# A change to a kernel

A Trainium2 kernel in raw Bass. Each change is traced through the code before it is run; then its result is given, and at the end why.

## The inputs

From the reference program:

~~~python
D_MODEL = 1024
BATCH = 1
SEQ = 512
DEPTH = 2
N_MIXERS = 2
N_META = 16
EXPAND = 2
E_POOL = EXPAND * D_MODEL
POOL_WINDOWS = (2, 4, 8, 16)
N_POOL_GROUPS = len(POOL_WINDOWS)
POOL_GROUP_DIM = E_POOL // N_POOL_GROUPS
E_HGRN = EXPAND * D_MODEL
HGRN_HEAD_DIM = 128
N_HGRN_HEADS = E_HGRN // HGRN_HEAD_DIM
CHUNK = 64
PAD_FRONT = (-N_META) % CHUNK
N_POOL_LAYERS = (DEPTH + 1) // 2
N_HGRN_LAYERS = DEPTH // 2
EPS = 1e-6
N_Q_HEADS = 8
N_KV_HEADS = 2
HEAD_DIM = 64
ATTN_WIDTH = N_Q_HEADS * HEAD_DIM
KV_WIDTH = N_KV_HEADS * HEAD_DIM
WINDOW = 128
ATTN_BLOCK = 128
GMLP_GROUPS = 4
GMLP_GROUP_DIM = 128
GMLP_WIDTH = GMLP_GROUPS * GMLP_GROUP_DIM
CHUNK_2 = 128
SPLITS = (ATTN_WIDTH, KV_WIDTH, KV_WIDTH, ATTN_WIDTH,
          GMLP_WIDTH, GMLP_WIDTH, GMLP_WIDTH, D_MODEL, D_MODEL)
IN_WIDTH = sum(SPLITS)
ALPHA = (2 * DEPTH) ** 0.25
BETA = (8 * DEPTH) ** -0.25
LN_EPS = 1e-5
_drawn_inputs = setup_inputs
def setup_inputs(seed=0):
    out = dict(first_inputs(seed))
    for name, value in second_inputs(seed + 1).items():
        if name != "x":
            out[name + "_2"] = value
    return out
def setup_inputs(seed=0):
    import zlib
    import numpy as np
    out = dict(_drawn_inputs(seed))
    spreads = {}
    factors = {'b_in_2': 8.0,
     'attn_sinks_2': 200.0,
     'gmlp_ln_g_2': 53.878,
     'gmlp_ln_b_2': 50.789,
     'w_spatial_2': 3.029,
     'b_spatial_2': 53.983,
     'b_out_2': 2.807,
     'w_branch_attn_2': 4.01}
    for name, (base, spread) in spreads.items():
        noise = np.random.default_rng([zlib.crc32(name.encode()), seed]).standard_normal(out[name].shape)
        drawn = base * np.exp(spread * noise) if base else spread * noise
        out[name] = __import__('jax').numpy.asarray(drawn.astype(out[name].dtype))
    for name, factor in factors.items():
        out[name] = (out[name] * factor).astype(out[name].dtype)
    return out
~~~

## The kernel

This version passes the check below. Parts that the changes do not touch are left out, as marked.

~~~python
from contextlib import ExitStack
import concourse.bass as bass
from concourse import mybir
F32 = mybir.dt.float32
F32R = mybir.dt.float32r
I32 = mybir.dt.int32
ALU = mybir.AluOpType
ACT = mybir.ActivationFunctionType
AX_X = mybir.AxisListType.X
P = 128
D = 1024
KT = D // P
META = 16
SEQ = 512
# ... lines 15 to 21 left out
CH = SEQ // P
# ... lines 23 to 90 left out
def program(nc, a, out):
    with ExitStack() as ctx:
        def sb(name, shape, dt=F32, where=ctx):
            return where.enter_context(nc.sbuf_tensor(name, shape, dt))
        def sem(name):
            return ctx.enter_context(nc.semaphore(name))
        acc = [ctx.enter_context(nc.psum_tensor(f"acc{s}", [P, 2, 512], F32)) for s in range(2)]
        aux = ctx.enter_context(nc.psum_tensor("aux", [P, 2, 512], F32))
        aux2 = ctx.enter_context(nc.psum_tensor("aux2", [P, 2, 512], F32))
# ... lines 100 to 116 left out
        ident = sb("ident", [P, P])
# ... lines 118 to 121 left out
        sq = [sqs[:, s, :] for s in range(2)]
        rstd = sb("rstd", [P, T])
        xns = sb("xns", [P, 2, T])
        xn = [xns[:, s, :] for s in range(2)]
# ... lines 126 to 151 left out
        with ExitStack() as in_b:
            fb, kb, gb = [], [], []
            q_second = sb("q_second", [P, 3, SEQ], where=in_b)
            for p in range(2):
                if p:
                    q_first = sb("q_first", [P, 3, SEQ], where=in_b)
                for bufs, name, w in ((fb, "fb", T), (kb, "kb", T), (gb, "gb", SEQ)):
# ... lines 159 to 163 left out
                    bufs.append([sb(f"{name}{p}{x}", [P, w], where=in_b) for x in range(2)])
# ... lines 165 to 179 left out
            kt = [sq[x][:, 0:SEQ - P].rearrange("p (c d) -> p c d", c=CH - 1) for x in range(2)]
            ktm = [sb(f"ktm{x}", [P, P], where=in_b) for x in range(2)]
            st = [sb(f"st{x}", [P, CH, P], where=in_b) for x in range(2)]
            og = [sq[x][:, 0:SEQ] for x in range(2)]
# ... lines 184 to 198 left out
        sinks = sb("sinks", [P, 8], where=in_c)
# ... lines 200 to 205 left out
        sb("y_place", [P, PAD_C], where=in_c)
        with ExitStack() as before_g:
            ws = sb("ws", [P, 4, P], where=before_g)
# ... lines 209 to 215 stand in the diff
            qs_a = sb("qs_a", [P, 4, SEQ], F32R, where=made_from)
            za = sb("za", [P, 4, SEQ], where=made_from)
            ug = sb("ug", [P, 4, SEQ], where=made_from)
            zg = sb("zg", [P, 4, SEQ], where=made_from)
        yah = sb("yah", [P, 4, SEQ], F32R, where=in_c)
        yal = sb("yal", [P, 4, SEQ], F32R, where=in_c)
        ygh = sb("ygh", [P, 4, SEQ], F32R, where=in_c)
        ygl = sb("ygl", [P, 4, SEQ], F32R, where=in_c)
        with ExitStack() as before_m:
            kf = sb("kf", [P, SEQ], where=before_m)
            vf = sb("vf", [P, SEQ], where=before_m)
# ... lines 227 to 238 stand in the diff
        junk = sqs[:, :, :].rearrange("p s t -> p (s t)")[:, 0:D]
        def tokens_only(x):
            return x[:, :, :].rearrange("p k t -> p (k t)")[:, META:META + KT * SEQ].rearrange("p (k t) -> p k t", k=KT)
# ... lines 242 to 253 left out
        c_landed, mask_landed = sem("c_landed"), sem("mask_landed")
# ... lines 255 to 277 left out
        lc_landed, ws_full, ws_ready = sem("lc_landed"), sem("ws_full"), sem("ws_ready")
        sigc_ready = sem("sigc_ready")
        qs_high, qs_low = sem("qs_high"), sem("qs_low")
        kc_high, kc_low = sem("kc_high"), sem("kc_low")
        vn_step = sem("vn_step")
# ... lines 283 to 289 stand in the diff
        mix_full, yg_step = sem("mix_full"), sem("yg_step")
        yghi_ready, yglo_ready = sem("yghi_ready"), sem("yglo_ready")
        m_ready, mhi_ready, mlo_ready = sem("m_ready"), sem("mhi_ready"), sem("mlo_ready")
# ... lines 293 to 302 left out
        def wait_apart(eng, name, *waits):
            for s, v in waits:
                eng.wait_ge(s, v)
            eng.sem_inc(passed[name], 1)
# ... lines 307 to 314 left out
        def split_hi(act, kind, m, landed, freed):
            act.wait_ge(raw_landed[(m // 2) % RAW], landed)
            if freed is not None:
                act.wait_ge(lin_done, freed)
            act.activation(piece(whi, kind, m), raw_view(kind, m), ACT.Copy).then_inc(hi_ready, 1)
        def split_lo(dve, kind, m, before):
            dve.wait_ge(hi_ready, before + m + 1)
            dve.tensor_tensor(piece(wlo, kind, m), raw_view(kind, m), piece(whi, kind, m),
                              ALU.subtract).then_inc(lo_ready, 1)
        def products(pe, dst, stat, mov, first, last):
            pe.matmul(dst, stat[0], mov[0], start=first, stop=False)
            pe.matmul(dst, stat[0], mov[1], start=False, stop=False)
            return pe.matmul(dst, stat[1], mov[0], start=False, stop=last)
        def unit(pe, slot, kind, m, half, K, rhs, tokens, k_wait=None, mid=None, late=None):
            hi, lo = piece(whi, kind, m), piece(wlo, kind, m)
            cols = slice(128 * half, 128 * half + 128)
            parts = [(0, 0 if rhs is of_xc else META, SEQ)] if tokens == SEQ else [(0, 0, TH), (1, TH, TH)]
            for n, (bank, t0, w) in enumerate(parts):
                for k in range(K):
                    if n == 0 and k_wait is not None:
# ... lines 335 to 337 left out
                    if mid is not None and k == K // 2 - 1 and tokens == SEQ:
                        mid()
                    if late is not None and n == 1 and k == K // 2 - 1:
                        late()
                if mid is not None and n == 0 and tokens == T:
# ... lines 343 to 350 left out
        def weighted_hi(act, v, k, wcol):
            act.activation(xhi[:, k, :], h[:, k, :], ACT.Copy, scale=vec1[:, wcol + k:wcol + k + 1])\
               .then_inc(xhi_ready, 1)
        def weighted_lo(dve, v, k, wcol):
            dve.wait_ge(xhi_ready, 8 * v + k + 1)
            dve.scalar_tensor_tensor(out=xlo[:, k, :], in0=h[:, k, :], scalar=vec1[:, wcol + k:wcol + k + 1],
                                     in1=xhi[:, k, :], op0=ALU.mult, op1=ALU.subtract).then_inc(xlo_ready, 1)
# ... lines 358 to 421 left out
        def first_products(pe, par, x):
            l0 = first_at(par, x)
            both = qall[x][:, l0:l0 + 2, :]
            for c, n in [(c, n) for c in range(CH) for n in range(4)]:
                rows = slice(32 * n, 32 * n + 32)
# ... lines 427 to 430 left out
        def level_products(pe, level, par, x):
# ... lines 432 to 437 left out
            for c, n in [(c, n) for c in range(CH) for n in range(4)] if level <= MASKED else []:
                rows = slice(32 * n, 32 * n + 32)
# ... lines 440 to 516 left out
        def b_vector_step(dve, s, pair, par, z=(zhib, zlob)):
            def scores_read(level, x):
# ... lines 519 to 532 left out
                elif level > MASKED:
                    for n in range(64 // m):
                        rows = slice(2 * m * n, 2 * m * n + m)
# ... lines 536 to 576 left out
            elif s == S_KV:
                for x in range(2):
# ... lines 579 to 583 left out
                    dve.tensor_copy(st[x][:, 0, :], aux2[:, x, 0:P]).then_inc(st_ready, 1)
# ... lines 585 to 596 left out
            elif s == S_ON:
                for x in range(2):
# ... lines 599 to 604 left out
                    if par:
                        done = dve.scalar_tensor_tensor(out=og[x][:, :], in0=aux2[:, x, :], scalar=weight,
                                                        in1=gb[par][x][:, :], op0=ALU.mult, op1=ALU.mult)
                    for q in range(0 if par else 4):
                        rows = turned_rows[:, SEQ * x + P * q:SEQ * x + P * q + P].rearrange("p (c i) -> p c i", c=CH)
                        done = dve.scalar_tensor_tensor(out=by_chunks(og[x][:, :])[:, :, q, :], in0=rows, scalar=weight,
# ... lines 611 to 613 left out
                for x in range(2):
                    dve.wait_ge(zbhi_ready, 2 * pair + x + 1)
                    at = 2 * par + x
                    dve.tensor_tensor(z[1][:, at, :], og[x][:, :], z[0][:, at, :], ALU.subtract)\
                       .then_inc(zblo_ready, 1)
        def outputs_blocks(dve, pair):
            for x in range(2):
                dve.wait_ge(on_ready, 1 + 2 * pair + x + 1)
                dve.transpose(st[x].rearrange("p c d -> p (c d)").rearrange("p (b c i) -> p c b i", b=4, c=CH),
                              by_chunks(xn[x][:, 0:SEQ])).then_inc(ot_blocks, 1)
        def b_scalar_step(act, s, pair, par, z=(zhib, zlob)):
            if 1 <= s < GROUPS:
                g = s - 1
                m = 2 ** (2 * g + 1)
                for x in range(2):
                    act.wait_ge(q_step, q_after(pair, 2 * g + 1, x))
                    act.activation(first_halves(q_of(2 * g + 3, par, x), m), first_halves(q_of(2 * g + 2, par, x), m),
                                   ACT.Copy).then_inc(q_copied, 1)
                lo = 0 if m < META else META
                for x in range(2):
                    act.wait_ge(k_step, k_after(pair, 2 * g + 1, x))
                    act.activation(second_halves(k_of(2 * g + 3, par, x)[:, lo:T], m),
                                   second_halves(k_of(2 * g + 2, par, x)[:, lo:T], m), ACT.Copy)\
                       .then_inc(k_copied, 1)
            elif s == S_KT:
                for x in range(2):
                    act.wait_ge(kt_full, 2 * pair + x + 1)
                    act.activation(kt[x][:, :, :], aux[:, x, 0:3 * P].rearrange("p (c d) -> p c d", c=3),
                                   ACT.Copy).then_inc(kt_ready, 1)
                    act.activation(ktm[x][0:META, :], aux[0:META, x, 3 * P:4 * P], ACT.Copy).then_inc(kt_ready, 1)
            elif s == S_O:
                for x in range(2):
                    act.wait_ge(o_full, 2 * pair + x + 1)
                    for c in range(CH):
                        done = act.activation(sq[x][:, P * c:P * c + P], aux[:, x, P * c:P * c + P],
# ... lines 649 to 653 left out
                for x in range(2):
                    for c in range(CH):
                        r = CH * x + c
                        done = act.activation(xn[x][:, P * c:P * c + P], aux[:, x, P * c:P * c + P], ACT.Copy,
                                              scale=om[:, 24 + r:25 + r])
                    done.then_inc(on_ready, 1)
            elif s == S_ON:
                for x in range(2):
                    act.wait_ge(zb_ready, 1 + 2 * pair + x + 1)
                    act.activation(z[0][:, 2 * par + x, :], og[x][:, :], ACT.Copy).then_inc(zbhi_ready, 1)
        def pair_units(i, part):
            if part == "first":
# ... lines 666 to 670 left out
        def pair_half(part, i):
            if part == "first":
                return UB // 2
            if part == "last":
                return U7 // 2
            return UB // 2 + (4 if part == "odd" else 8) + (B_STEPS // 2) * i
# ... lines 677 to 682 stand in the diff
        for entry in C_PLAN:
            stage, index, kind, m, half, u = entry
            if kind == "vg":
# ... lines 686 to 701 left out
        def c_slots():
            att = 0
            order = []
            for entry in C_PLAN:
                stage, index, kind, m, half, u = entry
# ... lines 707 to 718 stand in the diff
                        side.append(("mix", index))
                    order.append((entry, q, side))
            return order
# ... lines 722 to 744 left out
        def _(sp):
            def const(dst, src):
                sp.dma_start(dst, src).then_inc(const_landed, 16)
            def x_part(rows, cols, landed):
                sp.dma_start(xt[:, rows.start // P:rows.stop // P, cols],
                             a["x"][0][rows, cols].rearrange("(c p) n -> p c n", p=P)).then_inc(landed, 16)
# ... lines 751 to 754 left out
            sp.dma_start(ident[:, :], a["c_ident"]).then_inc(first_landed, 16)
# ... lines 756 to 837 left out
            for i in range(DEPTH):
# ... lines 839 to 855 left out
                for n, (kind, src) in enumerate(chunks):
                    N = C_PIECES // 2 * i + n
                    if n == len(chunks) - 2:
                        sp.wait_ge(yalo_ready, 4 * i + 4)
# ... lines 860 to 872 left out
        def _(pool):
# ... lines 874 to 877 left out
            for k in range(1, KT):
# ... lines 879 to 881 left out
                pool.tensor_tensor(xn[0], sq[0] if k == 1 else xn[0], sq[k % 2], ALU.add).then_inc(sq_summed, 1)
# ... lines 883 to 919 left out
            pool.dma_start(nd[:, :], a["c_nd"]).then_inc(c_landed, 16)
            pool.dma_start(causal[:, :], a["c_causal"]).then_inc(c_landed, 16)
# ... lines 922 to 925 left out
        def _(pe):
# ... lines 927 to 940 left out
            def first_rows():
                pe.wait_ge(first_landed, 32)
                pe.transpose(acc[0][:, 0, NW0:FNW], rows1[NW0:FNW, :], ident[NW0:FNW, NW0:FNW]).then_inc(vec_full, 1)
# ... lines 944 to 948 left out
            def vectors():
                pe.wait_ge(const_landed, 16 * 6)
                pe.wait_ge(rstd_first, 2)
                pe.transpose(aux2[:, 0, 0:N_V1], rows1[:, :], ident[0:N_V1, 0:N_V1]).then_inc(vec_full, 1)
                pe.transpose(aux2[:, 1, 0:N_V2], rows2[:, :], ident[0:N_V2, 0:N_V2]).then_inc(vec_full, 1)
# ... lines 954 to 1063 left out
            def b_pair(i, part, process):
                pair, u0, p0 = pair_units(i, part)
                slot = 0
                def side():
# ... lines 1068 to 1071 left out
                for j, (what, x) in enumerate(PAIR_UNITS):
                    pe.wait_ge(acc_done[x], pair_half(part, i) + j // 2)
                    pe.wait_ge(lo_ready, p0 + j + 1 + CREDIT)
                    first = part == "first" and j == 0
                    unit(pe, x, "k8", j, 0, KT, of_x, T if what in "fi" else SEQ,
                         (lambda k: pe.wait_ge(xlo_ready, KT + k + 1)) if first else None, side,
# ... lines 1078 to 1086 left out
            b_pair(None, "first", None)
# ... lines 1088 to 1096 left out
            def g2_part(c, j):
# ... lines 1098 to 1100 left out
                for n in range(4):
                    pe.matmul(dst[:, P * n:P * n + P], h[:, 4 * j + n, META + P * c:META + P * c + P],
                              ident[:, :], start=(n == 0), stop=False, is_transpose=True)
# ... lines 1104 to 1116 left out
            def g3_part(dst, c, j, tiles, first, last):
                for k in tiles:
# ... lines 1119 to 1123 left out
                    mm = products(pe, dst[:, j, :], (zh[:, P * c:P * c + P], zl[:, P * c:P * c + P]),
                                  (hi[:, k % 2, :], lo[:, k % 2, :]), first and k == tiles[0],
# ... lines 1126 to 1140 left out
            def turn(b, c):
                pe.wait_ge(x_ready, 4 * b + c + 1)
                pe.wait_ge(xtlo_ready, 4 * b + c)
                dst = aux2
                for k in range(KT):
                    mm = pe.transpose(dst[:, k // 4, P * (k % 4):P * (k % 4) + P],
                                      xr[:, c, P * k:P * k + P], ident[:, :])
# ... lines 1148 to 1160 left out
            for j in range(2):
                g3_part(acc[1], 3, j, (0, 1, 2, 3), True, True)
                if j == 0:
# ... lines 1164 to 1172 stand in the diff
                        for x in range(2):
# ... lines 1174 to 1187 stand in the diff
                    lo = 0 if b else P
                    keys = slice(P * (b - 1) + lo, P * (b + 1))
                    for x in range(2):
                        q = qs[2 * p + x][:, P * b:P * b + P]
# ... lines 1192 to 1207 stand in the diff
                    for c in range(CH):
                        mm = pe.transpose(aux2[:, 0, P * c:P * c + P], vf[:, P * c:P * c + P], ident[:, :])
                    mm.then_inc(vtc_full, 1)
                elif what == "ws":
                    pe.wait_ge(lc_landed, 96 * i + 96)
                    for g in range(4):
# ... lines 1214 to 1221 stand in the diff
                    pe.wait_ge(yg_step, 1 + 12 * i + max(3 * n - 2, 0))
                    for c in range(CH):
                        mm = pe.matmul(aux[:, 1, P * c:P * c + P], vn[:, c, P * n:P * n + P], wst[:, n, :],
# ... lines 1225 to 1271 left out
            def wo_second(i, c):
                if c >= 2:
                    pe.wait_ge(y1_ready, 4 * i + c - 1)
                if i == DEPTH - 1 and c == CH - 1:
                    for dst, cols in ((aux[:, 1, 0:LAST], slice(0, LAST)), (aux2[:, 0, 0:512 - LAST], slice(LAST, 512))):
# ... lines 1277 to 1300 left out
            for i in range(DEPTH):
# ... lines 1302 to 1306 left out
                for (stage, index, kind, m, half, u), q, side in C_ORDER:
# ... lines 1308 to 1323 left out
                    else:
                        k_wait = None
                        if stage in ("bra", "brg"):
                            y, ready = ((yah, yal), yalo_ready) if stage == "bra" else ((ygh, ygl), yglo_ready)
# ... lines 1328 to 1333 left out
                    for what, n in side:
                        side_tensor(i, what, n)
                wo_first(i)
                for c in range(CH):
# ... lines 1338 to 1344 stand in the diff
            act.dma_start(mt[:, :], a["meta_tokens"]).then_inc(meta_landed, 16)
            act.dma_start(raw[0][:, 0:512].rearrange("p (k n) -> p k n", n=256), w_in_a[:, 0:2, 0:256])\
               .then_inc(first_half, 16)
            act.dma_start(xt[:, 0:2, 2 * P:4 * P], a["x"][0][0:2 * P, 2 * P:4 * P].rearrange("(c p) n -> p c n", p=P))\
               .then_inc(x_landed[1], 16)
            def row_squares(half, tiles):
                cols = slice(4 * P * half, 4 * P * half + 4 * P)
                act.wait_ge(x_landed[2 * half + 1], 16 if half else 32)
                for c in tiles:
                    if half and c < 2:
                        act.wait_ge(sx_ready, c + 1)
                    place = xsq[:, c, :] if c < 2 else (xn if half else sq)[c - 2][:, 0:4 * P]
                    act.activation(place, xt[:, c, cols], ACT.Square, accum_out=ss[:, c, half:half + 1])\
                       .then_inc(sx_ready, 1)
            def x_high(k):
                act.wait_ge(xt_turned, k + 1)
                act.activation(xhi[:, k, META:T], x_turned(k), ACT.Copy,
                               scale=vec1[:, NW0 + k:NW0 + k + 1]).then_inc(xhi_ready, 1)
            def half_hi(m):
                act.activation(piece(whi, "k8", m)[:, 0:4, :], raw_view("k8", m)[:, 0:4, :], ACT.Copy)\
                   .then_inc(half_high, 1)
            def rest_hi(m):
                act.activation(piece(whi, "k8", m)[:, 4:KT, :], raw_view("k8", m)[:, 4:KT, :], ACT.Copy)\
# ... lines 1368 to 1374 left out
            act.activation(xhi[:, :, 0:META], meta_w, ACT.Copy).then_inc(meta_high, 1)
# ... lines 1376 to 1398 left out
            act.activation(rstd[:, META:T], aux2[:, 0, :], ACT.Copy).then_inc(rstd_first, 1)
            act.activation(rstd[:, 0:META], aux2[:, 1, 0:META], ACT.Copy).then_inc(rstd_first, 1)
# ... lines 1401 to 1407 left out
            def u_hi(G, n):
                act.wait_ge(win_step, 1 + WIN_AT[G] + (G + 3) * (n + 1))
                act.activation(uhi[:, n, :], pu[n % 2][:, :], ACT.Copy).then_inc(uhi_ready, 1)
            for i in range(A_ITERS):
                for u, (gg, stage, n, kind, m, half) in enumerate(A_PLAN):
# ... lines 1413 to 1422 left out
                    if stage == "grp":
                        act.wait_ge(acc_done[slot], UA // 2 + (A_UNITS // 2) * i + u // 2 + 1)
                        act.activation(zhia[:, n, :], pz[slot][:, :], ACT.Copy).then_inc(zahi_ready, 1)
# ... lines 1426 to 1430 left out
                    if stage == "out" and G == NG - 1:
# ... lines 1432 to 1435 left out
                        act.activation(sq[n % 2][:, :], h[:, n, :], ACT.Square).then_inc(sq_ready, 1)
# ... lines 1437 to 1439 left out
            def b_pair(i, part, process, after):
# ... lines 1441 to 1443 left out
                def side():
# ... lines 1445 to 1513 left out
            def last_norm_scalar():
                pair = 2 * NG - 1
                for x in range(2):
                    act.wait_ge(o_full, 2 * pair + x + 1)
                    for c in range(CH):
                        done = act.activation(sq[x][:, P * c:P * c + P], aux[:, x, P * c:P * c + P],
# ... lines 1520 to 1525 left out
                for c in range(CH):
                    done = act.activation(xn[1][:, P * c:P * c + P], aux[:, 1, P * c:P * c + P], ACT.Copy,
                                          scale=om[:, 24 + CH + c:25 + CH + c])
                done.then_inc(on_second, 1)
            for s in range(STEPS):
# ... lines 1531 to 1534 left out
                if s in (1, 2):
                    c = 1 + s
                    act.wait_ge(ht_full, c - 1)
                    act.activation(xr[:, c, :].rearrange("p (j n) -> p j n", j=2), acc[c % 2][:, :, :],
                                   ACT.Copy).then_inc(acc_done[c % 2], 1)
# ... lines 1540 to 1551 left out
            def turned_hi(b, c):
                act.wait_ge(xt_full, 4 * b + c + 1)
                src = aux2
                act.activation(xch[:, :, P * c:P * c + P],
                               src[:, :, :].rearrange("p j (k t) -> p (j k) t", t=P), ACT.Copy)\
# ... lines 1557 to 1579 left out
            deviation(0, 3)
            c_split_hi(3)
            turned_hi(0, 2)
# ... lines 1583 to 1612 stand in the diff
                act.wait_ge(lin_done, c_base(i))
                act.dma_start(brow[:, :], a["b_out_2"][i:i + 1, :].to_broadcast([P, D])).then_inc(brow_landed, 16)
                def rows(dst, src):
                    act.dma_start(dst, src).then_inc(lc_landed, 16)
                def row(name, w):
                    return a[name][i:i + 1, :].to_broadcast([P, w])
                rows(ws[:, :, :], a["w_spatial_2"].rearrange("l g t s -> t (l g) s")[:, 4 * i:4 * i + 4, :])
                rows(bvg[:, :], a["b_in_2"][i:i + 1, P * COL2["vg"]:P * COL2["vg"] + 512]
                     .to_broadcast([P, 512]))
                rows(gvg[:, :], row("gmlp_ln_g_2", 512))
                rows(bevg[:, :], row("gmlp_ln_b_2", 512))
                rows(bsp[:, :, :].rearrange("p g t -> p (g t)"),
                     a["b_spatial_2"].rearrange("l g t -> l (g t)")[i:i + 1, :].to_broadcast([P, 512]))
                rows(sinks[:, :], row("attn_sinks_2", 8))
                for (stage, index, kind, m, half, u), q, side in C_ORDER:
# ... lines 1628 to 1633 left out
                    if stage == "q":
# ... lines 1635 to 1639 left out
                        for x in range(2):
                            own = slice(HD * x, HD * x + HD)
                            act.activation(qs[2 * n + x][own, :], qf[n % 2][own, :], ACT.Copy).then_inc(qs_high, 1)
                    elif stage in ("k", "v"):
                        act.activation((kf if stage == "k" else vf)[:, :], psum, ACT.Identity, bias=b)\
                           .then_inc(acc_done[slot], 1)
                        if stage == "k":
                            act.wait_ge(acc_done[slot], c_done(i, u))
                            for kv in range(2):
                                for x in range(2):
                                    act.activation(kch[kv][HD * x:HD * x + HD, :],
                                                   kf[HD * kv:HD * kv + HD, :], ACT.Copy).then_inc(kc_high, 1)
                    elif stage in ("za", "zg"):
                        act.activation(sgc[slot][:, :], psum, ACT.Sigmoid, bias=b).then_inc(sigc_ready, 1)
                    elif stage == "u":
                        act.activation(ug[:, n, :], psum, ACT.Gelu, bias=b).then_inc(acc_done[slot], 1)
                    elif stage in ("ga", "gg"):
# ... lines 1657 to 1667 left out
                    for what, s in side:
                        if what == "att":
                            att_scalar(i, s, vn_gelu if stage == "vg" and q == 3 else None)
                        elif what == "vtc":
                            act.wait_ge(vtc_full, i + 1)
                            act.activation(vtc[:, :, :], aux2[:, 0, :].rearrange("p (c d) -> p c d", c=CH),
                                           ACT.Copy).then_inc(vtc_ready, 1)
                        elif what == "mix":
                            act.wait_ge(yg_step, 1 + 12 * i + 3 * s + 3)
                            act.activation(ygh[:, s, :], xn[s % 2][:, 0:SEQ], ACT.Copy).then_inc(yghi_ready, 1)
# ... lines 1678 to 1680 left out
                    if stage == "brg":
                        act.wait_ge(m_ready, 8 * i + index + 1)
                        act.activation(mhi[:, index, :], gac[:, n, :], ACT.Copy).then_inc(mhi_ready, 1)
# ... lines 1684 to 1708 left out
        def _(dve):
            for counted in (zb_ready, asc_ready, ya_ready, yg_step, k_ready, win_step,
                            qg_ready, qg_ready):
                dve.sem_inc(counted, 1)
            dve.sem_inc(lo_ready, CREDIT)
# ... lines 1714 to 1723 left out
            def x_low(k):
                dve.wait_ge(xhi_ready, k + 1)
                dve.scalar_tensor_tensor(out=xlo[:, k, META:T], in0=x_turned(k),
                                         scalar=vec1[:, NW0 + k:NW0 + k + 1], in1=xhi[:, k, META:T],
                                         op0=ALU.mult, op1=ALU.subtract).then_inc(xlo_ready, 1)
            def half_lo(m):
                dve.wait_ge(half_high, m + 1)
                dve.tensor_tensor(piece(wlo, "k8", m)[:, 0:4, :], raw_view("k8", m)[:, 0:4, :],
                                  piece(whi, "k8", m)[:, 0:4, :], ALU.subtract).then_inc(half_low, 1)
            def rest_lo(m):
                dve.wait_ge(hi_ready, m + 1)
                dve.tensor_tensor(piece(wlo, "k8", m)[:, 4:KT, :], raw_view("k8", m)[:, 4:KT, :],
                                  piece(whi, "k8", m)[:, 4:KT, :], ALU.subtract).then_inc(lo_ready, 1)
            x_low(0)
            dve.wait_ge(meta_high, 1)
            dve.tensor_tensor(xlo[:, :, 0:META], meta_w, xhi[:, :, 0:META], ALU.subtract).then_inc(meta_high, 1)
# ... lines 1740 to 1773 left out
            def bounds_first():
# ... lines 1775 to 1781 left out
                dve.tensor_tensor(lbt[:, 1, :], l0, lbt[:, 0, :], ALU.subtract).then_inc(lb_step, 1)
                dve.tensor_tensor(lbt[:, 2, :], l1, lbt[:, 0, :], ALU.subtract).then_inc(lb_step, 1)
            def bounds_last():
# ... lines 1785 to 1794 left out
                dve.tensor_tensor(lb[:, :], lbt[:, 2, :], lbt[:, 0, :], ALU.subtract).then_inc(lb_step, 1)
# ... lines 1796 to 1811 left out
            for i in range(A_ITERS):
                for u, (gg, stage, n, kind, m, half) in enumerate(A_PLAN):
# ... lines 1814 to 1883 left out
                    if i == 0 and u == 4:
                        dve.wait_ge(vec_full, 3)
                        dve.tensor_copy(vec1[:, FNW:N_V1], aux2[:, 0, FNW:N_V1]).then_inc(vec_ready, 1)
                        dve.tensor_copy(vec2[:, :], aux2[:, 1, 0:N_V2]).then_inc(vec_ready, 1)
# ... lines 1888 to 1891 left out
            def b_pair(i, part, process, after, hold=False):
# ... lines 1893 to 1895 left out
                def side():
# ... lines 1897 to 1957 left out
            def split_lo_at(p0, m, kind):
                dve.wait_ge(hi_ready, p0 + m + 1)
                dve.tensor_tensor(piece(wlo, kind, m), raw_view(kind, m), piece(whi, kind, m),
                                  ALU.subtract).then_inc(lo_ready, 1)
# ... lines 1962 to 2010 left out
            def turned_lo(b, c):
                dve.wait_ge(xthi_ready, 4 * b + c + 1)
                src = aux2
                dve.tensor_tensor(xcl[:, :, P * c:P * c + P],
                                  src[:, :, :].rearrange("p j (k t) -> p (j k) t", t=P),
                                  xch[:, :, P * c:P * c + P], ALU.subtract).then_inc(xtlo_ready, 1)
# ... lines 2017 to 2081 left out
            def y_second(i, c, held=False):
# ... lines 2083 to 2090 left out
                if i == DEPTH - 1 and c == CH - 1:
                    for half in range(2):
                        cols = slice(512 * half, 512 * half + 512)
                        dve.scalar_tensor_tensor(out=xr[:, c, cols], in0=xr[:, c, cols], scalar=lnst[:, c, 12:13],
                                                 in1=lng[:, cols], op0=ALU.subtract, op1=ALU.mult)\
# ... lines 2096 to 2102 left out
                dve.scalar_tensor_tensor(out=xr[:, c, :], in0=xr[:, c, :], scalar=lnst[:, c, 12:13], in1=lng,
                                         op0=ALU.subtract, op1=ALU.mult).then_inc(xg_ready, 1)
# ... lines 2105 to 2127 left out
            def q_low(i, n):
                for x in range(2):
# ... lines 2130 to 2132 left out
                    dve.tensor_tensor(head[other, :], qf[n % 2][own, :], head[own, :], ALU.subtract)\
                       .then_inc(qs_low, 1)
            def k_low(i):
                dve.wait_ge(kc_high, 4 * i + 4)
                for kv in range(2):
                    own = slice(HD * kv, HD * kv + HD)
                    for x in range(2):
                        dve.tensor_tensor(kcl[kv][HD * x:HD * x + HD, :], kf[own, :], kch[kv][own, :],
                                          ALU.subtract).then_inc(kc_low, 1)
            def att_vector(i, s):
                base = 16 * i
                if 1 <= s < len(ATT) + 1:
                    t = s - 1
                    lo, z = (0 if ATT[t][1] else P), t % 2
                    dve.wait_ge(aexp, 2 * (base + t) + 2)
                    dve.reciprocal(sm[z][:, 2, :], sm[z][:, 1, :]).then_inc(aprob, 1)
                    dve.wait_ge(aprob, 3 * (base + t) + 1)
                    for x in range(2):
                        dve.tensor_scalar(pr[z][:, x, lo:2 * P], pr[z][:, x, lo:2 * P], sm[z][:, 2, x:x + 1], None,
                                          ALU.mult).then_inc(aprob, 1)
                if s < len(ATT):
                    p, b = ATT[s]
                    lo, z = (0 if b else P), s % 2
                    if b < 2:
                        dve.tensor_copy(sc[z][:, :, 2 * P:2 * P + 1], sinks[:, 2 * p:2 * p + 2].unsqueeze(2))\
                           .then_inc(sink_ready, 1)
                    dve.wait_ge(asc_full, base + s + 1)
                    for x in range(2):
                        dve.scalar_tensor_tensor(out=sc[z][:, x, lo:2 * P], in0=nd[:, lo:], scalar=SLOPES[2 * p + x],
                                                 in1=aux[:, x, lo:2 * P],
                                                 op0=ALU.mult, op1=ALU.add).then_inc(asc_ready, 1)
# ... lines 2164 to 2180 stand in the diff
                dve.wait_ge(mix_full, 4 * i + g + 1)
                dve.tensor_tensor(y.rearrange("p (c t) -> p c t", c=CH),
                                  aux[:, 1, :].rearrange("p (c t) -> p c t", c=CH),
# ... lines 2184 to 2189 left out
                dve.tensor_tensor(ygl[:, g, :], y, ygh[:, g, :], ALU.subtract).then_inc(yglo_ready, 1)
# ... lines 2191 to 2204 left out
            def vg_affine(i, c):
# ... lines 2206 to 2208 left out
                dve.scalar_tensor_tensor(out=v, in0=v, scalar=vgst[:, c, 6:7], in1=gvg[:, :],
                                         op0=ALU.subtract, op1=ALU.mult).then_inc(vgn, 1)
# ... lines 2211 to 2213 left out
            def merged_low(i, index):
                dve.wait_ge(mhi_ready, 8 * i + index + 1)
                dve.tensor_tensor(mlo[:, index, :], gac[:, index % 4, :], mhi[:, index, :], ALU.subtract)\
# ... lines 2217 to 2222 left out
            for i in range(DEPTH):
                for (stage, index, kind, m, half, u), q, side in C_ORDER:
# ... lines 2225 to 2227 left out
                    if stage in ("za", "zg"):
                        dve.wait_ge(sigc_ready, 8 * i + (4 if stage == "zg" else 0) + n + 1)
                        dve.scalar_tensor_tensor(out=(za if stage == "za" else zg)[:, n, :], in0=psum,
# ... lines 2231 to 2233 left out
                    elif stage == "vg" and q == 3:
                        dve.wait_ge(lin_done, step)
                        dve.wait_ge(lc_landed, 96 * i + 96)
# ... lines 2237 to 2239 left out
                    elif stage == "bra":
                        dve.wait_ge(lin_done, step)
                        dve.tensor_tensor(gac[:, n, :], psum, gac[:, n, :], ALU.mult).then_inc(acc_done[slot], 1)
                    elif stage == "ga" and index == 4:
                        merged_low(i, 3)
                    elif stage == "brg":
# ... lines 2246 to 2250 left out
                    elif stage in ("k", "v"):
# ... lines 2252 to 2255 left out
                    for what, s in side:
# ... lines 2257 to 2269 left out
                    for what, s in side:
                        if what == "att":
                            att_vector_out(i, s)
                        elif what == "ws":
                            dve.wait_ge(c_landed, 32)
                            dve.wait_ge(ws_full, i + 1)
                            dve.tensor_tensor(wst[:, :, :], aux2[:, 1, :].rearrange("p (g t) -> p g t", g=4),
                                              causal[:, None, :].to_broadcast([P, 4, P]), ALU.mult)\
                               .then_inc(ws_ready, 1)
# ... lines 2279 to 2351 left out
~~~

## The check

Each version is built for the chip and then run in the instruction-level simulator with its race detector on. The run must end, and the outputs must be finite and agree with the reference within bounds. A version can fail by a data race, a semaphore race, a deadlock, NaN or inf, wrong values, a read of memory that it has not written, or a refusal by the build. The simulator fills memory that was never written with NaN and refuses most reads of bytes that still belong to an earlier tile.

## Change 1, to the kernel above

~~~diff
--- before.py
+++ after.py
@@ -209,7 +209,7 @@
             qs_b = sb("qs_b", [P, 4, SEQ], F32R, where=before_g)
             with ExitStack() as in_rows:
                 brow = sb("brow", [P, D], where=in_rows)
-            pt_more = [sb(f"pt{s}", [P, 4, P], where=before_g) for s in (2, 3)]
+            pt_second = sb("pt_second", [P, 2, 4, 4, 32], where=before_g)
         gac = sb("gac", [P, 4, SEQ], where=in_c)
         ggc = sb("ggc", [P, 4, SEQ], where=in_c)
         with ExitStack() as made_from:
@@ -227,12 +227,15 @@
             vtc = sb("vtc", [P, CH, P], where=before_m)
             sc = [sb(f"sc{s}", [P, 2, 2 * P + 1], where=before_m) for s in range(2)]
             pr = [sb(f"pr{s}", [P, 2, 2 * P + 1], where=before_m) for s in range(2)]
-            pt = [sb(f"pt{s}", [P, 4, P], where=before_m) for s in range(2)] + pt_more
+            pt_first = sb("pt_first", [P, 2, 4, 4, 32], where=before_m)
+            pt_pairs = [pt_first, pt_second]
+            pt = [pt_pairs[t // 2][:, t % 2, :, :, :] for t in range(4)]
             sgc = [xn[0][:, 0:SEQ], rstd[:, 0:SEQ]]
         with ExitStack() as after_m:
             mlo = sb("mlo", [P, KT, SEQ], F32R, where=after_m)
         in_c.close()
         qs = [(qs_a, qs_b)[n // 4][:, n % 4, :] for n in range(8)]
+        pb = [rows[:, 0:SEQ].rearrange("p (b n j) -> p b n j", b=4, n=4) for rows in (sq[1], xn[1], kf)]
         qf = [s[:, :, :].rearrange("p x k -> p (x k)")[:, 0:SEQ] for s in sc]
         lng = sqs[:, :, :].rearrange("p s t -> p (s t)")[:, 0:D]
         lnb = xns[:, :, :].rearrange("p s t -> p (s t)")[:, 0:D]
@@ -283,7 +286,9 @@
         vtc_full, vtc_ready = sem("vtc_full"), sem("vtc_ready")
         asc_full, asc_ready, arow = sem("asc_full"), sem("asc_ready"), sem("arow")
         aexp, aprob, sink_ready = sem("aexp"), sem("aprob"), sem("sink_ready")
-        apt_full, apt_ready, ao_full = sem("apt_full"), sem("apt_ready"), sem("ao_full")
+        pb_ready, pb_sent = sem("pb_ready"), [sem(f"pb_sent{n}") for n in range(3)]
+        pt_landed = sem("pt_landed")
+        ao_full = sem("ao_full")
         ya_ready, yahi_ready, yalo_ready = sem("ya_ready"), sem("yahi_ready"), sem("yalo_ready")
         vgb_ready, vgg_ready, vgn, vgr_ready = (sem("vgb_ready"), sem("vgg_ready"), sem("vgn"),
                                                 sem("vgr_ready"))
@@ -677,6 +682,9 @@
         def c_base(i):
             return LC + C_STEPS * i
         ATT = [(p, b) for p in range(4) for b in range(CH)]
+        VALUES_AT = {10: 0, 14: 1, 17: 2, 19: 3}
+        BACK_AT = {4: 0, 6: 1, 10: 2, 11: 3, 14: 4, 15: 5, 17: 6, 18: 7}
+        p_turn = nc.dram_tensor("p_turn", (32, len(ATT), 4, SEQ), F32).ap()
         STEP_OF = {}
         FREED = {}
         n_steps = 0
@@ -707,12 +715,13 @@
                 for q in range(4 if kind == "vg" else 1):
                     side = []
                     if stage == "za" and index == 0:
-                        side.append(("vtc", 0))
-                        side.append(("ws", 0))
+                        pass
                     elif att < len(ATT) and stage in ("za", "u", "vg", "zg", "ga", "gg"):
                         side.append(("att", att))
+                        if att == 6:
+                            side += [("vtc", 0), ("ws", 0)]
                         att += 1
-                    elif att < len(ATT) + 3 and att >= len(ATT):
+                    elif att <= max(VALUES_AT) and att >= len(ATT):
                         side.append(("att", att))
                         att += 1
                     if stage in ("gg",) and index < 4:
@@ -1164,9 +1173,10 @@
                     turn(0, 1)
             def att_tensor(i, s):
                 base = 16 * i
-                for t in range(s - 6, s - 2) if s >= 6 and s % 4 == 2 else ():
+                for t in range(4 * VALUES_AT[s], 4 * VALUES_AT[s] + 4) if s in VALUES_AT else ():
                     p, b = ATT[t]
-                    pe.wait_ge(apt_ready, 1 + base + t + 1)
+                    if b == 0:
+                        pe.wait_ge(pt_landed, 32 * (base + t + 4))
                     if b == 0:
                         pe.wait_ge(ya_ready, 1 + 4 * i + p)
                     for kb_ in range(0 if b else 1, 2):
@@ -1174,14 +1184,13 @@
                             kv = (2 * p + x) // 4
                             mm = pe.matmul(aux2[HD * x:HD * x + HD, 1, P * b:P * b + P],
                                            vtc[:, b - 1 + kb_, HD * kv:HD * kv + HD],
-                                           pt[t % 4][:, 2 * x + kb_, :],
+                                           pt[t % 4][:, :, 2 * x + kb_, :],
                                            start=(kb_ == (0 if b else 1)), stop=(kb_ == 1))
                     mm.then_inc(ao_full, 1)
                 if s < len(ATT):
                     p, b = ATT[s]
                     if s == 0:
                         pe.wait_ge(kc_low, 4 * i + 4)
-                        pe.wait_ge(ws_ready, i + 1)
                     if b == 0:
                         pe.wait_ge(qs_low, 8 * i + 2 * p + 2)
                     pe.wait_ge(asc_ready, 1 + 2 * (base + s))
@@ -1192,16 +1201,6 @@
                         pe.matmul(aux[:, x, lo:2 * P], q, kch[p // 2][:, keys], start=True, stop=False)
                         mm = pe.matmul(aux[:, x, lo:2 * P], q, kcl[p // 2][:, keys], start=False, stop=True)
                     mm.then_inc(asc_full, 1)
-                if 2 <= s < len(ATT) + 2:
-                    t = s - 2
-                    b = ATT[t][1]
-                    pe.wait_ge(aprob, 3 * (base + t) + 3)
-                    pe.wait_ge(apt_ready, 1 + base + t)
-                    for x in range(2):
-                        for kb_ in range(0 if b else 1, 2):
-                            mm = pe.transpose(aux2[:, 0, P * (2 * x + kb_):P * (2 * x + kb_ + 1)],
-                                              pr[t % 2][:, x, P * kb_:P * kb_ + P], ident[:, :])
-                    mm.then_inc(apt_full, 1)
             def side_tensor(i, what, n):
                 if what == "vtc":
                     pe.wait_ge(acc_done[1], c_done(i, 5))
@@ -1214,8 +1213,9 @@
                         mm = pe.transpose(aux2[:, 1, P * g:P * g + P], ws[:, g, :], ident[:, :])
                     mm.then_inc(ws_full, 1)
                 elif what == "att":
-                    if n == 0:
+                    if n == min(VALUES_AT):
                         pe.wait_ge(vtc_ready, i + 1)
+                        pe.wait_ge(ws_ready, i + 1)
                     att_tensor(i, n)
                 else:
                     pe.wait_ge(vn_step, 4 * i + 4)
@@ -1338,7 +1338,6 @@
                     wo_second(i, c)
         @block.scalar
         def _(act):
-            act.sem_inc(apt_ready, 1)
             act.sem_inc(on_ready, 1)
             act.dma_start(xt[:, 0:2, 0:2 * P], a["x"][0][0:2 * P, 0:2 * P].rearrange("(c p) n -> p c n", p=P))\
                .then_inc(x_landed[0], 16)
@@ -1583,30 +1582,36 @@
             turned_hi(0, 3)
             def att_scalar(i, s, between=None):
                 base = 16 * i
+                if between is not None:
+                    between()
                 if 2 <= s < len(ATT) + 2:
-                    t = s - 2
-                    z, first = t % 2, (0 if ATT[t][1] else 1)
-                    act.wait_ge(apt_full, base + t + 1)
-                    if t >= 4:
-                        act.wait_ge(ao_full, base + t - 3)
+                    n = base + s - 2
+                    act.wait_ge(pb_ready, 2 * n + 2)
+                    act.dma_start(p_turn[:, s - 2, :, :].rearrange("p a n -> a p n"), pb[n % 3].rearrange("p b n j -> p (b n j)")).then_inc(pb_sent[n % 3], 16)
+                if s in BACK_AT:
+                    t = 2 * BACK_AT[s]
+                    for n in (base + t, base + t + 1):
+                        act.wait_ge(pb_sent[n % 3], 16 * (n // 3) + 16)
                     if t == 2:
                         act.wait_ge(res_ready, 4 * i + 4)
-                    act.activation(pt[t % 4][:, :, :].rearrange("p (x k) q -> p x k q", x=2)[:, :, first:, :],
-                                   aux2[:, 0, :].rearrange("p (x k q) -> p x k q", x=2, k=2)[:, :, first:, :],
-                                   ACT.Copy).then_inc(apt_ready, 1)
-                if between is not None:
-                    between()
+                    if base + t >= 4:
+                        act.wait_ge(ao_full, base + 4 * (t // 4))
+                    for b in range(4):
+                        act.dma_start(pt_pairs[t // 2 % 2][32 * b:32 * b + 32, :, :, :, :].rearrange("p t a n j -> p (t a) (n j)"),
+                                      p_turn[:, t:t + 2, :, P * b:P * b + P].rearrange("p t a n -> p (t a) n")).then_inc(pt_landed, 16)
                 if s < len(ATT):
                     lo, z = (0 if ATT[s][1] else P), s % 2
                     act.wait_ge(arow, base + s + 1)
+                    if i and s < 2:
+                        act.wait_ge(pb_ready, 2 * (base + s - 1))
                     for x in range(2):
                         act.activation(pr[z][:, x, lo:], sc[z][:, x, lo:], ACT.Exp,
                                        bias=sm[z][:, 0, x:x + 1], accum_out=sm[z][:, 1, x:x + 1])\
                            .then_inc(aexp, 1)
-                if s >= 3 and ATT[s - 3][1] == CH - 1:
-                    p = ATT[s - 3][0]
+                if s in VALUES_AT:
+                    p = VALUES_AT[s]
                     act.wait_ge(ya_ready, 1 + 4 * i + p + 1)
-                    act.activation(yah[:, p, :], sq[p % 2][:, 0:SEQ], ACT.Copy).then_inc(yahi_ready, 1)
+                    act.activation(yah[:, p, :], sq[0][:, 0:SEQ], ACT.Copy).then_inc(yahi_ready, 1)
             for i in range(DEPTH):
                 def bias(col):
                     return vec2[:, NIN2 * i + col:NIN2 * i + col + 1]
@@ -2164,17 +2169,31 @@
                     dve.wait_ge(asc_ready, 1 + 2 * (base + s) + 2)
                     dve.wait_ge(sink_ready, 8 * i + 2 * p + min(b, 1) + 1)
                     dve.tensor_reduce(sm[z][:, 0, :], sc[z][:, :, lo:], AX_X, ALU.max, negate=True).then_inc(arow, 1)
+                if 1 <= s < len(ATT) + 1:
+                    t = s - 1
+                    first, z = (0 if ATT[t][1] else 1), t % 2
+                    dve.wait_ge(aprob, 3 * (base + t) + 3)
+                    n = base + t
+                    if n >= 3:
+                        dve.wait_ge(pb_sent[n % 3], 16 * (n // 3))
+                    for x in range(2):
+                        dve.transpose(pb[n % 3][:, :, 2 * x + first:2 * x + 2, :].rearrange("p b k j -> p k b j"),
+                                      pr[z][:, x, P * first:2 * P].rearrange("p (k b j) -> p k b j", b=4, j=32))\
+                           .then_inc(pb_ready, 1)
             def att_gate(i, s):
-                if s >= 3 and ATT[s - 3][1] == CH - 1:
-                    p = ATT[s - 3][0]
-                    dve.wait_ge(ao_full, 16 * i + s - 2)
-                    dve.tensor_tensor(sq[p % 2][:, 0:SEQ], aux2[:, 1, :], za[:, p, :], ALU.mult)\
+                if s in VALUES_AT:
+                    p = VALUES_AT[s]
+                    dve.wait_ge(ao_full, 16 * i + 4 * p + 4)
+                    if 4 * i + p:
+                        dve.wait_ge(yahi_ready, 4 * i + p)
+                        dve.wait_ge(yalo_ready, 4 * i + p)
+                    dve.tensor_tensor(sq[0][:, 0:SEQ], aux2[:, 1, :], za[:, p, :], ALU.mult)\
                        .then_inc(ya_ready, 1)
             def att_vector_out(i, s):
-                if s >= 3 and ATT[s - 3][1] == CH - 1:
-                    p = ATT[s - 3][0]
+                if s in VALUES_AT:
+                    p = VALUES_AT[s]
                     dve.wait_ge(yahi_ready, 4 * i + p + 1)
-                    dve.tensor_tensor(yal[:, p, :], sq[p % 2][:, 0:SEQ], yah[:, p, :], ALU.subtract)\
+                    dve.tensor_tensor(yal[:, p, :], sq[0][:, 0:SEQ], yah[:, p, :], ALU.subtract)\
                        .then_inc(yalo_ready, 1)
             def mix_vector(i, g):
                 y, w0 = xn[g % 2][:, 0:SEQ], 12 * i + 3 * g
~~~

### Trace

1. Hunks, in order.
 - Allocation: `pt_more` (2 x 2048 B) becomes `pt_second` (2·4·4·32·4 = 4096 B). `pt0`/`pt1` become `pt_first`, the same size.
 - `pb` names three views: `sq[1]`, `xn[1]`, `kf`.
 - Semaphores: `apt_full` and `apt_ready` go. `pb_ready`, three `pb_sent` and `pt_landed` come.
 - `VALUES_AT`, `BACK_AT` and the DRAM tensor `p_turn` [32,16,4,512] are new.
 - `c_slots`: `vtc` and `ws` move from za 0 to the slot of att 6. Attention steps run to 19.
 - PE: values at s = 10, 14, 17, 19. The `ws_ready` and `vtc_ready` waits move from s = 0 to s = 10. The PE transposes of `pr` go.
 - ACT: sends `pb` to DRAM and brings it back to `pt`. `yah` is read from `sq[0]`.
 - DVE: 32x32 transposes of `pr` into `pb`. Gate and low part use `sq[0]`.

2. Layout. The DVE block transpose gives `pb[32A+i, b, a, j]` = probability of query 32A+j and key 32b+i, with a = 2x+k. The store puts it at `p_turn[i, t, A, 128b+32a+j]`. The load puts block b on partitions 32b..32b+31, so `pt[32b+i, A, a, j]` is right, and `[:, :, 2*x+kb_, :]` walks A then j, i.e. 128 queries. The values are correct.

3. Operands. The transpose reads and writes fp32 in SBUF in 32-wide blocks, as `outputs_blocks` does. The store has [4,32,512] against [128,512], 65536 elements on each side. The SBUF partition is dim 0 on every side. The Trainium skill's DMA page describes each side's access pattern separately and takes k from both slowest dims (128 and 4, so 4). The builder's own shape rule is not visible, which leaves a small risk.

4. Is unwritten memory sent for b = 0? With `first` = 1 the a = 0 and 2 columns of `pb` are stale. `pb[0]` and `pb[1]` are old work areas, and `kf` was written in full at stage k. PE reads only kb_ = 1 for b = 0. Stale finite data goes unused.

5. `pb` reuse. n = 3 waits `pb_sent[0]` >= 16, which is the send of n = 0. n = 17 waits `pb_sent[2]` >= 80, the sends 2, 5, 8, 11, 14. n = 18 waits 96, the six sends 0 to 15 by threes. Only one DMA is in flight per semaphore, so partial increments cannot mislead. `kf`: its readers are ACT's `kch` copies and DVE's `k_low`, which waits `kc_high`, both before n = 2.

6. `pt` counts. Each return makes four DMAs, 64. Values p = 0 need returns 0 and 1: 128 = 32·4. Return 2 (t = 4) first waits `ao_full` >= 4, so it cannot feed the wait for 128. p = 3: 512 = 32·16. Layer 1, p = 0: 640 = 512+128. These are exact.

7. Can steps lock each other? ACT at s = 10 waits `ao_full` >= 4, produced by PE at s = 10, which needs returns issued at s = 4 and 6 and `ya_ready` >= 1, pre-incremented. At s = 17 ACT waits `ao_full` >= 12, PE's values of the same s, with returns 4 and 5 issued at 14 and 15. At s = 19 returns 6 and 7 came at 17 and 18. No cycle appears in the printed lines. Whether step 19 precedes the first `bra` unit depends on `C_PLAN`, left out.

8. `pr` reuse. At s >= 2 ACT has waited `pb_ready` >= 2n+2 with n = base+s-2, the last reader of `pr[s%2]`. At s = 0 of layer 1 it waits 2·15 = 30, which is the end of n = 14, same parity. That hazard is closed.

9. `sq[0]`: gate p >= 1 waits `yahi_ready` and `yalo_ready` at 4i+p, so the earlier readers are finished. `pt_second` on `brow`: return 1 keeps the `res_ready` wait.

10. Next, the moved block and the waits that travel with it. DVE's `ws` branch holds `dve.wait_ge(c_landed, 32)` and `dve.wait_ge(ws_full, i + 1)`. PE's `ws` branch holds `pe.wait_ge(lc_landed, 96 * i + 96)` before `ws_full`. At za 0 these came before att 0 on DVE. Now they come after att 6.

11. Who relied on them? `att_vector(i, 0)` does `dve.tensor_copy(sc[z][:, :, 2 * P:2 * P + 1], sinks[:, 2 * p:2 * p + 2].unsqueeze(2))` with no wait in front. `sinks` is filled by `rows(sinks[:, :], row("attn_sinks_2", 8))`, the sixth DMA on `lc_landed`, 6·16 = 96. Formerly DVE had `ws_full` >= 1, hence all 96. Now the reads for s = 0, 1, 4, 5 have no such ordering through `ws_full`.

12. The same step reads `nd` in `in0=nd[:, lo:]`. `nd` arrives from Pool's `pool.dma_start(nd[:, :], a["c_nd"]).then_inc(c_landed, 16)`. The only printed DVE wait on `c_landed` is the one now after att 6. The `asc_full` wait in front proves the scores, and PE's s = 0 waits (`kc_low`, `qs_low`, `asc_ready`) say nothing about either DMA. The old `ws_ready` wait on PE at s = 0, a second path, is gone as well.

13. Could another wait cover s = 0? `elif stage == "vg" and q == 3` waits `lc_landed` 96i+96. vg slots themselves carry att steps, and the old plan needed za 0's `vtc` before att 0, so vg cannot precede att 0; its q = 3 comes after att 0. ACT issued the DMAs, but issue is not completion: the Trainium skill's DMA page says only the full increment shows that data has landed. Lines 2225-2227, 2252-2255 and 2257-2269 are left out; the printed lines give no earlier wait.

14. Other effects of the move: `vtc` and `wst` are first read at s = 10 or later, behind `vtc_ready` and `ws_ready`; aux2 bank 1 is likewise protected before the values.

15. Weighing. The DRAM round trip counts out correctly. The missing ordering at att 0 holds on every schedule as far as printed: DVE reads `sinks` and then `nd` against DMA writes that nothing orders. The race detector should report it whether or not the bytes have arrived. The forecast is a data race, first on `sinks` at layer 0, step 0; the remaining doubt is an unprinted wait, or a builder refusal of the store's shapes.

Verdict before the run: it fails with a data race (chance of passing: 17 in 100).

### Result

The version failed with a data race.

~~~text
RaceCondition: Single-core race (core 0)
READ(sinks) without proper synchronization with prior op WRITE(sinks) that updates lc_landed to 96, but this READ only waited on lc_landed >= 0. The prior op is SDMA packets on HWDGE queue of Activation (qActDynamicHW) engines 0,1,2,3,4,5,6,7,8,9,10,11,12,13,14,15 (#42 on engine 0).
Prior Instruction I-14072 : ACT DMACopy out=[dt.float32@sinks_set:[[8, 128], [1, 8]]] in=[dt.float32@in_attn_sinks_2_set:[[0, 128], [1, 8]]] queue=qActDynamicHW mode=Copy oob_is_err=True cce_op=AluOpType.bypass single_packet=False ant_dge_precooked=True  update:S[lc_landed]+=16
Current Instruction I-17067 : DVE TensorCopy out=[dt.float32@sc0_set+256:[[514, 128], [257, 2]]] in=[dt.float32@sinks_set:[[8, 128], [1, 2]]]  update:S[sink_ready]++1
~~~

## Trying a fix

Step 11 found this fault: I-17067 is `att_vector`'s copy of `sinks` into `sc0`, which waits `lc_landed` >= 0 where I-14072, the sixth row DMA, brings 96. Step 12's `nd` has the same gap. Both need completion waits before att 0's reads on DVE.

~~~diff
--- before.py
+++ after.py
@@ -2159,4 +2159,7 @@
                     p, b = ATT[s]
                     lo, z = (0 if b else P), s % 2
+                    if s == 0:
+                        dve.wait_ge(lc_landed, 96 * i + 96)
+                        dve.wait_ge(c_landed, 32)
                     if b < 2:
                         dve.tensor_copy(sc[z][:, :, 2 * P:2 * P + 1], sinks[:, 2 * p:2 * p + 2].unsqueeze(2))\
~~~

Counts of 96 and 192 on `lc_landed` cover all six row DMAs of each layer, and 32 on `c_landed` covers `nd` and `causal`. ACT issues the rows before its `C_ORDER` loop, so the new waits should form no cycle. Later DVE reads inherit the order. The remaining risk is a hazard behind this one, most likely an unprinted user of `sq[1]`, `xn[1]` or `kf` while `pb` occupies them. Chance of passing: 73 in 100.

The patched version passed the check.

The pass confirms that the race on `sinks` is gone with both waits in place; the `lc_landed` wait is the one that orders that read. It does not prove the need for the `c_landed` wait, since no run tested it alone, and the patched version was not run on a chip. The patch cures the fault and keeps the change whole. DVE's att 0 again waits for all six row DMAs, as before the change, and the `c_landed` wait in the "ws" branch is now redundant. The check names no other place.

## Why change 1 failed

The rule that decides the case is on the Trainium skill's DMA page: a reader is ordered after a DMA by its completion semaphore, and only the full increment means that all data has landed. Before the change, `("ws", 0)` at za 0 gave DVE that order through `ws_full` and `c_landed`, ahead of its first attention step. On a chip a late DMA would give wrong sinks, in layer 1 likely those of layer 0 (not run). The harm depends on timing.

The trace in hindsight. The forecast was right, and step 11 decided it. Step 12's second gap, the read of `nd`, rests on the printed lines and is not named by the message, so no run shows it; the patched version orders that read as well. Step 13 inferred the place of the vg slots without `C_PLAN` and left open whether an unprinted wait covers step 0; the message settles that for `sinks`. Step 3's doubt about the store's shapes is settled as far as the build and simulator go, because the patched version keeps them. Step 7's doubt about step 19 and the first `bra` unit is settled there likewise.

To carry over. When a block of side work is moved later in an engine's order, list each wait inside it, including those it reaches through another engine's semaphore, and check every read and write that now comes before it against the DMAs and the other engines' work that those waits covered.
